# A change to a kernel

A Trainium2 kernel in raw Bass. Each change is traced through the code before it is run; then its result is given, and at the end why.

## The inputs

From the reference program:

~~~python
D_MODEL = 1024
BATCH = 1
SEQ = 256
DEPTH = 1
D_MIX = D_MODEL
ATTN_HEADS = 8
HEAD_DIM = 64
D_ATTN = ATTN_HEADS * HEAD_DIM
CONV_GROUPS = 8
D_CONV = D_MIX - D_ATTN
CONV_WIDTH = 3
IDX_HEADS = 8
IDX_DIM = 64
MAX_TOPK = 256
Q_BLOCK = 128
PEER_HEADS = 8
PEER_KEYS = 128
PEER_EXPERTS = PEER_KEYS * PEER_KEYS
PEER_HALF = 128
PEER_QDIM = 2 * PEER_HALF
PEER_TOPK = 16
EPS = 1e-6
SPLITS = [D_ATTN, D_ATTN, D_ATTN, D_CONV, D_CONV, D_CONV, IDX_HEADS * IDX_DIM, IDX_DIM, IDX_HEADS]
D_IN = sum(SPLITS)
DEPTH_2 = 2
N_Q_HEADS = 8
N_KV_HEADS = 2
ATTN_WIDTH = N_Q_HEADS * HEAD_DIM
KV_WIDTH = N_KV_HEADS * HEAD_DIM
WINDOW = 128
ATTN_BLOCK = 128
GMLP_GROUPS = 4
GMLP_GROUP_DIM = 128
GMLP_WIDTH = GMLP_GROUPS * GMLP_GROUP_DIM
CHUNK = 128
SPLITS_2 = (ATTN_WIDTH, KV_WIDTH, KV_WIDTH, ATTN_WIDTH,
          GMLP_WIDTH, GMLP_WIDTH, GMLP_WIDTH, D_MODEL, D_MODEL)
IN_WIDTH = sum(SPLITS_2)
ALPHA = (2 * DEPTH_2) ** 0.25
BETA = (8 * DEPTH_2) ** -0.25
LN_EPS = 1e-5
def setup_inputs(seed=0):
    out = dict(first_inputs(seed))
    for name, value in second_inputs(seed + 1).items():
        if name != "x":
            out[name + "_2"] = value
    return out
def setup_inputs(seed=0):
    import zlib
    import numpy as np
    out = dict(_drawn_inputs(seed))
    spreads = {}
    factors = {'norm2_w': 3.552,
     'q_norm_w': 8.0,
     'k_norm_w': 8.0,
     'conv_b': 8.0,
     'attn_out_norm_w': 4.049,
     'conv_out_norm_w': 4.512,
     'b_in_2': 8.0,
     'attn_sinks_2': 58.396,
     'gmlp_ln_g_2': 64.0,
     'gmlp_ln_b_2': 64.0,
     'b_spatial_2': 29.177,
     'b_out_2': 3.041}
    for name, (base, spread) in spreads.items():
        noise = np.random.default_rng([zlib.crc32(name.encode()), seed]).standard_normal(out[name].shape)
        drawn = base * np.exp(spread * noise) if base else spread * noise
        out[name] = __import__('jax').numpy.asarray(drawn.astype(out[name].dtype))
    for name, factor in factors.items():
        out[name] = (out[name] * factor).astype(out[name].dtype)
    return out
~~~

## The kernel

This version passes the check below. Parts that the changes do not touch are left out, as marked.

~~~python
from collections import namedtuple
from contextlib import ExitStack
import concourse.bass as bass
from concourse import mybir
ALU = mybir.AluOpType
ACT = mybir.ActivationFunctionType
AX = mybir.AxisListType.X
F32 = mybir.dt.float32
F32R = mybir.dt.float32r
I32 = mybir.dt.int32
U32 = mybir.dt.uint32
P = 128
T = 256
# ... lines 14 to 16 left out
HEADS, DH = 8, 64
# ... lines 18 to 21 left out
EXPERT_HEADS, KEYS, PICKS = 8, 128, 16
LAYERS = 2
# ... lines 24 to 39 left out
BQ, BK, BUG, BZG, BZA, BGA, BGG, BOUT, LNG, LNB, LCOLS = 0, 4, 5, 9, 13, 17, 25, 33, 41, 49, 57
# ... lines 41 to 60 left out
    for n, (name, at, width, chunks) in enumerate(units):
# ... lines 62 to 76 left out
    at = [0]
# ... lines 78 to 84 left out
def groups_of(g):
    sizes = [GROUP] * (PICKS // GROUP)
    if g == NT * EXPERT_HEADS - 1:
        sizes[-1:] = [2, 1, 1]
    at, out = 0, []
# ... lines 90 to 93 left out
LAST_PICK = NT * EXPERT_HEADS * PICKS - 1
# ... lines 95 to 101 left out
class Chain:
    def __init__(self, eng, sem, spare=None):
        self.eng, self.sem, self.base, self.n, self.spare = eng, sem, 0, 0, spare
# ... lines 105 to 107 left out
    def wait(self, back=0):
        self.eng.wait_ge(self.sem, self.base + self.n - back)
# ... lines 110 to 114 left out
    def enter(self, i, per):
        self.start = self.base + self.n
        self.base, self.n, self.per = i * per + self.start, 0, per
    def leave(self, trips):
        assert self.n == self.per, (self.n, self.per)
        self.base, self.n, self.spare = self.start + trips * self.per, 0, None
def build(nc, a, out):
    ctx = ExitStack()
    with ctx:
        def sb(name, shape, dt=F32):
            return ctx.enter_context(nc.sbuf_tensor(name, shape, dt))
        def sem(name):
            return ctx.enter_context(nc.semaphore(name))
        wring = sb("wring", [P, RING, WUNIT])
# ... lines 129 to 131 left out
        low_pairs = sb("low_pairs", [P, LOW_SLOTS, 2 * D])
        rows = sb("rows", [P, PAIRS, 2 * D])
        xT = sb("xT", [P, KC, T])
        hT = sb("hT", [P, KC, T])
        work = sb("work", [P, 8192])
        wsT = sb("wsT", [P, LAYERS * 4, P])
        pq = sb("pq", [P, 2, 2, T])
        sink = sb("sink", [P, LAYERS, HEADS])
        cols = sb("cols", [P, COLS])
        lcol = sb("lcol", [P, LAYERS, LCOLS])
        mod = sb("mod", [P, 48])
        gain = sb("gain", [P, KC])
        eps = sb("eps", [P, 2])
        ident = sb("ident", [P, P])
        ones = sb("ones", [P, P])
        mean = sb("mean", [P, P])
        blk = sb("blk", [P, P])
        rstd = sb("rstd", [P, T])
        smax = sb("smax", [P, NT, HEADS])
        ssum = sb("ssum", [P, NT, HEADS])
        ssink = sb("ssink", [P, NT, HEADS])
        warm = sb("warm", [P, 1])
        ystat = sb("ystat", [P, NT, 2])
        top8 = sb("top8", [P, NT, 8])
        bn = sb("bn", [P, NT, 6])
        mv = sb("mv", [P, NT, 2])
# ... lines 158 to 162 left out
                self.at += n
                assert self.at <= self.ap.shape[1]
                return self.ap[:, self.at - n:self.at]
        r1 = Area(flat)
        ada = r1.take(ADA_RING * D).rearrange("p (s d) -> p s d", s=ADA_RING)
        cbc = r1.take(D)
        sq = r1.take(KC * T).rearrange("p (c t) -> p c t", t=T)
        p_buf = [r1.take(HEADS * P), r1.take(HEADS * T)]
        pt_buf = [r1.take(HEADS * P), r1.take(HEADS * T)]
        cc = r1.take(HC * T).rearrange("p (c t) -> p c t", t=T)
        ytok = r1.take(NT * 512).rearrange("p (n f) -> p n f", n=NT)
        w1 = Area(work[:, :])
        iqT = w1.take(HC * T).rearrange("p (c t) -> p c t", t=T)
        ikT = w1.take(T)
        iw = w1.take(NT * HEADS).rearrange("p (n h) -> p n h", n=NT)
        qn = w1.take(HC * T).rearrange("p (c t) -> p c t", t=T)
        kn = w1.take(HC * T).rearrange("p (c t) -> p c t", t=T)
        v1 = w1.take(NT * 512).rearrange("p (n f) -> p n f", n=NT)
        score = [w1.take(P), w1.take(T)]
        left = [w1.take(P), w1.take(T)]
        keep = [w1.take(P), w1.take(T)]
        u = w1.take(HC * (T + 2)).rearrange("p (c t) -> p c t", t=T + 2)
        cb = w1.take(HC * T).rearrange("p (c t) -> p c t", t=T)
        yaT = iqT
        relu = p_buf
        w2 = Area(work[:, :])
        w2.take(4096)
        s_all = w2.take(NT * EXPERT_HEADS * 2 * KEYS).rearrange("p (g k) -> p g k", k=2 * KEYS)
        w3 = Area(work[:, :])
        diag = w3.take(PICKS * P).rearrange("p (j q) -> p j q", q=P)
        s_left = w3.take(2 * KEYS).rearrange("p (s k) -> p s k", s=2)
        half_top = w3.take(2 * PICKS).rearrange("p (s k) -> p s k", s=2)
        half_idx = w3.take(2 * PICKS).bitcast(U32).rearrange("p (s k) -> p s k", s=2)
        combo = w3.take(PICKS * PICKS)
        combo_left = w3.take(PICKS * PICKS)
        top = w3.take(PICKS)
        pos = w3.take(PICKS).bitcast(U32)
        place = w3.take(2 * PICKS).bitcast(U32).rearrange("p (s k) -> p s k", s=2)
        hit = w3.take(2 * PICKS * PICKS).rearrange("p (s k n) -> p s k n", s=2, n=PICKS)
        picked = w3.take(2 * PICKS).rearrange("p (s k) -> p s k", s=2)
        expert = [w3.take(PICKS).bitcast(I32) for _ in range(EXPERTS)]
        negtop = w3.take(1)
        gate = [w3.take(PICKS) for _ in range(EXPERTS)]
        gate_sum = [w3.take(1) for _ in range(EXPERTS)]
        gate_inv = [w3.take(1) for _ in range(EXPERTS)]
        dots = [w3.take(PICKS) for _ in range(2)]
        act_dots = [w3.take(PICKS) for _ in range(2)]
# ... lines 210 to 215 stand in the diff
        r4 = Area(flat)
        qT = r4.take(HC * T).rearrange("p (c t) -> p c t", t=T)
        kT = r4.take(T)
        v2 = r4.take(NT * P).rearrange("p (n f) -> p n f", n=NT)
        vg = r4.take(NT * 512).rearrange("p (n f) -> p n f", n=NT)
        p2 = r4.take(HEADS * (P + T))
        p2_buf = [p2[:, 0:HEADS * P], p2[:, HEADS * P:]]
        pt2 = r4.take(HEADS * (P + T))
        pt2_buf = [pt2[:, 0:HEADS * P], pt2[:, HEADS * P:]]
        za = r4.take(HC * T).rearrange("p (c t) -> p c t", t=T)
        ug = r4.take(HC * T).rearrange("p (c t) -> p c t", t=T)
        zg = r4.take(HC * T).rearrange("p (c t) -> p c t", t=T)
        ytok2 = r4.take(NT * 512).rearrange("p (n f) -> p n f", n=NT)
        sgg = p2[:, 0:KC * T].rearrange("p (c t) -> p c t", t=T)
        brow = r4.take(LAYERS * LROWS)[0:1].rearrange("o (l n) -> o l n", l=LAYERS)
        ya2T = qT
        sga = hT
        w4 = Area(work[:, :])
        xb = w4.take(KC * T).rearrange("p (c t) -> p c t", t=T)
        res = w4.take(KC * T).rearrange("p (c t) -> p c t", t=T)
        bias8 = w4.take(HEADS * T).rearrange("p (h k) -> p h k", k=T)
        sq2 = pt2[:, 0:KC * T].rearrange("p (c t) -> p c t", t=T)
        lnv = w4.take(LAYERS * 2 * 512).rearrange("p (l k f) -> p l k f", l=LAYERS, k=2)
        distance = rstd[:, :].bitcast(I32)
        def full(ap):
            return ap.bitcast(F32)
        pj = ctx.enter_context(nc.psum_tensor("pj", [P, 2, 512], F32))
        aux = ctx.enter_context(nc.psum_tensor("aux", [P, 6, 512], F32))
        peer_sum = [aux[:, 2 + 2 * t:4 + 2 * t, :].rearrange("p b n -> p (b n)") for t in range(NT)]
        h2_tok = [pj[:, :, :].rearrange("p b n -> p (b n)"), aux[:, 0:2, :].rearrange("p b n -> p (b n)")]
        x_loaded, c_loaded, cols_loaded, par_loaded = sem("x_loaded"), sem("c_loaded"), sem("cols_loaded"), sem("par_loaded")
        w_loaded = [sem(f"w_loaded{s}") for s in range(RING)]
        ada_loaded = [sem(f"ada_loaded{s}") for s in range(ADA_RING)]
        ada_used = sem("ada_used")
        pool_chain, dve_chain, act_chain = sem("pool_chain"), sem("dve_chain"), sem("act_chain")
        pool_spare, dve_spare, sp_spare = sem("pool_spare"), sem("dve_spare"), sem("sp_spare")
        const_ready = sem("const_ready")
        c_silu = sem("c_silu")
        squares = sem("squares")
        sums = sem("sums")
        h_weighted, rstd_ready, mod_ready = sem("h_weighted"), sem("rstd_ready"), sem("mod_ready")
        std_ready = sem("std_ready")
        h_ready = sem("h_ready")
        h_scaled = sem("h_scaled")
        proj = sem("proj")
        w_hi = {"a": sem("w_hi_act"), "p": sem("w_hi_pool")}
        w_lo = {"d": sem("w_lo_dve"), "p": sem("w_lo_pool")}
        h_split, mix_hi, mix_split = sem("h_split"), sem("mix_hi"), sem("mix_split")
        xh_ready, x_split = sem("xh_ready"), sem("x_split")
        y_hi, y_split, merged_hi, merged_split = sem("y_hi"), sem("y_split"), sem("merged_hi"), sem("merged_split")
        taken_act, taken_dve = sem("taken_act"), sem("taken_dve")
        idx_raw, idx_relu, idx_score, idx_causal, keep_ready = (
            sem("idx_raw"), sem("idx_relu"), sem("idx_score"), sem("idx_causal"), sem("keep_ready"))
        qk_sq, qk_sum, qk_std, qk_ready = sem("qk_sq"), sem("qk_sum"), sem("qk_std"), sem("qk_ready")
        u_ready, conv_y, conv_sq, conv_sum, conv_std, conv_done = (
            sem("u_ready"), sem("conv_y"), sem("conv_sq"), sem("conv_sum"), sem("conv_std"), sem("conv_done"))
        def at(l, per, k):
            return k if l is None else l * per + k
        names = ("logits", "negmax", "probs", "p_turned", "p_out", "summed", "y_ready",
                 "y_sq", "y_std", "y_turned", "y_done", "sink_in", "sink_exp")
        att1 = {s: sem(f"att1_{s}") for s in names}
        att2 = {s: sem(f"att2_{s}") for s in names}
        queries, queries_out = sem("queries"), sem("queries_out")
        expert_scores, scores_out = sem("expert_scores"), sem("scores_out")
        late_loaded = sem("late_loaded")
        h2_turned = sem("h2_turned")
        routed, gate_exp, dotted, dots_act, weighted, diag_ready = (
            sem("routed"), sem("gate_exp"), sem("dotted"), sem("dots_act"), sem("weighted"), sem("diag_ready"))
        pair_loaded = [sem(f"pair_loaded{s}") for s in range(SLOTS)]
        pair_used = sem("pair_used")
        x_ready = sem("x_ready")
        bias_iota, bias_lin, bias_ready = sem("bias_iota"), sem("bias_lin"), sem("bias_ready")
        vn_ready, vn_std, vn_stat = sem("vn_ready"), sem("vn_std"), sem("vn_stat")
        mixed, yg_ready, gated = sem("mixed"), sem("yg_ready"), sem("gated")
        xb_ready = sem("xb_ready")
# ... lines 291 to 296 stand in the diff
        OWN_2 = ["a"] * (4 + 1 + 1 + NT + 4 + 4 + 4 + 8 + 8) + ["d"] * 24
        M1, M2 = len(OWN_1), len(OWN_2)
        assert len(BANKS_1) % 2 == 0 and len(BANKS_2) % 2 == 0
        def seats(banks):
            out, m = [], 0
            for b, n in enumerate(banks):
                out += [(b, j, m, m + n) for j in range(n)]
                m += n
            return out
        SEATS_1, SEATS_2 = seats(BANKS_1), seats(BANKS_2)
        assert len(SEATS_1) == M1 and len(SEATS_2) == M2
        def chunk_out(m, l=None, width=T):
            b, j, _, _ = (SEATS_1 if l is None else SEATS_2)[m]
            return pj[:, b % 2, j * T:j * T + width]
        def chunk_wait(eng, m, l=None):
            if l is None:
                eng.wait_ge(proj, SEATS_1[m][3])
            else:
                eng.wait_ge(proj, l * M2 + (M1 + SEATS_2[m][3]))
        def done(units, token_major):
            n, out = 0, []
            for name, at, width, _ in units:
                for j in range(width // P):
                    if name not in token_major:
                        n += 1
                        out.append(n)
                    else:
                        n += NT if at and j == 0 else 0
                        out.append(n if at else n + 1)
                n += name == "idx"
            return out
        DONE_1 = done(UNITS_1[:MIX_UNITS], ("v",))
        DONE_2 = done(UNITS_2, ("vg",))
        assert DONE_1[-1] == M1 and DONE_2[-1] == M2
        A1, D1 = OWN_1.count("a"), OWN_1.count("d")
        A2, D2 = OWN_2.count("a"), OWN_2.count("d")
        def bank_free(pe, m, l=None):
            own, at_ = (OWN_1, SEATS_1) if l is None else (OWN_2, SEATS_2)
            b, j, first, _ = at_[m]
            if j == 0 and b >= 2:
                last = at_[first - 1][2]
                who = own[last - 1]
                n = own[:last].count(who)
                taken_ = {"a": taken_act, "d": taken_dve}[who]
                if l is None:
                    pe.wait_ge(taken_, n)
                else:
                    pe.wait_ge(taken_, l * {"a": A2, "d": D2}[who] + {"a": A1, "d": D1}[who] + n)
# ... lines 345 to 417 left out
        def _(sp):
# ... lines 419 to 435 left out
                            sp.wait_ge(proj, DONE_1[last_piece(was, PIECES_1)] + 1)
                    elif UNITS_1[was][0] == "wq":
                        sp.wait_ge(queries, UNITS_1[was][1] // P + 2)
                    else:
                        sp.wait_ge(expert_scores, UNITS_1[was][1] // (2 * KEYS) + 2)
                if n:
                    load_unit(n)
                for k in ADA_AFTER.get(n, ()):
                    load_ada(k)
            sp.wait_ge(queries, 2 * EXPERT_HEADS)
            sp.wait_ge(expert_scores, EXPERT_HEADS)
            with sp.Fori(0, LAYERS) as l:
                for n, (name, at, width, chunks) in enumerate(UNITS_2):
                    slot = (N1 + n) % RING
                    if n == 1:
                        sp.wait_ge(pair_loaded[LAST_PICK % SLOTS], 16 * (LAST_PICK // SLOTS + 1))
                        sp.sem_inc(sp_spare)
                    if n >= RING:
                        last = last_piece(n - RING, PIECES_2)
                        if last and PIECES_2[last - 1].unit == n - RING and LO_2[last - 1] != LO_2[last]:
                            split_wait(sp, last - 1, l)
                            sp.sem_inc(sp_spare)
                        split_wait(sp, last, l)
                    else:
                        k = last_piece(n - RING + N2, PIECES_2)
                        who = LO_2[k]
                        sp.wait_ge(w_lo[who], l * LO_2.count(who) + (LO_1.count(who) - LO_2[k + 1:].count(who)))
                    sp.dma_start(wring[:, slot, 0:width * chunks],
                                 a["w2"][bass.ds(l, 1), :, AT_2[n]:AT_2[n + 1]].rearrange("o p n -> (o p) n")).then_inc(w_loaded[slot], 16)
            sp.wait_ge(x_ready, KC * (1 + LAYERS))
            sp.dma_start(out.rearrange("c p t -> p c t"), xT[:, :, :]).then_inc(stored, 16)
            sp.wait_ge(stored, 16)
        @block.gpsimd
        def _(pool):
            chain = Chain(pool, pool_chain)
            spare = pool_spare
            pool.memset(eps[:, 0:1], RMS_EPS).then_inc(const_ready, 1)
            pool.memset(eps[:, 1:2], LN_EPS).then_inc(const_ready, 1)
            pool.memset(ones[:, :], 1.0).then_inc(const_ready, 1)
            pool.memset(mean[:, :], 1.0 / D).then_inc(const_ready, 1)
            chain.link(pool.memset(ident[:, :], 0.0))
            pool.affine_select(out=ident[:, :], in_=ident[:, :], compare_op=ALU.not_equal, fill=1.0, base=0,
                               pattern=[[-1, P]], channel_multiplier=1).then_inc(const_ready, 1)
            chain.link(pool.memset(blk[:, :], 1.0))
            pool.affine_select(out=blk[:, 0:DH], in_=blk[:, 0:DH], compare_op=ALU.is_ge, fill=0.0, base=DH - 1,
                               pattern=[[0, DH]], channel_multiplier=-1).then_inc(const_ready, 1)
            pool.affine_select(out=blk[:, DH:], in_=blk[:, DH:], compare_op=ALU.is_ge, fill=0.0, base=-DH,
# ... lines 483 to 488 stand in the diff
                pool.tensor_tensor(hT[:, c, :], hT[:, c, :], rstd[:, :], ALU.mult).then_inc(h_scaled, 1)
            for n in range(4, 12):
                split_lo(pool, "p", n)
            for t in range(NT):
                pool.wait_ge(idx_score, t + 1)
                pool.affine_select(out=score[t], in_=score[t], compare_op=ALU.is_ge, fill=LOW, base=t * P,
                                   pattern=[[-1, (t + 1) * P]], channel_multiplier=1).then_inc(idx_causal, 1)
# ... lines 496 to 508 stand in the diff
                    n = g * PICKS + j
                    if n >= SLOTS:
                        pool.wait_ge(pair_used, n - SLOTS + 1)
                    pool.indirect_dma_start(
# ... lines 513 to 518 stand in the diff
                                          base=P, pattern=[[0, HEADS], [-1, T]], channel_multiplier=1))
            pool.affine_select(out=bias8[:, :, :], in_=bias8[:, :, :], compare_op=ALU.is_ge, fill=MASKED,
                               base=-1, pattern=[[0, HEADS], [1, T]], channel_multiplier=-1).then_inc(bias_ready, 1)
            pool.wait_ge(pair_used, LOW_PICKS)
            with pool.Fori(0, LAYERS) as l:
                split_hi(pool, 0, l)
                split_lo(pool, "p", 0, l)
                split_hi(pool, 3, l)
                pool.wait_ge(x_ready, l * KC + KC)
                pool.wait_ge(taken_dve, l * D2 + D1)
                pool.sem_inc(spare)
                for c in range(KC):
                    ins = pool.tensor_scalar(xb[:, c, :], xT[:, c, :], ALPHA, None, ALU.mult)
                    ins.then_inc(xb_ready, 1)
                for n in range(14, 22, 2):
                    split_hi(pool, n, l)
                for n in range(38, 58):
                    split_lo(pool, "p", n, l)
        @block.scalar
        def _(act):
            chain = Chain(act, act_chain)
            act.dma_start(cbc, a["c"].partition_broadcast(P).rearrange("p o d -> p (o d)")).then_inc(c_loaded, 16)
            act.dma_start(cols[:, :], a["cols"]).then_inc(cols_loaded, 16)
            act.wait_ge(c_loaded, 16)
            nc.scalar.activation(cbc, cbc, ACT.Silu).then_inc(c_silu, 1)
            act.wait_ge(x_loaded, 16)
            for c in range(KC):
                nc.scalar.activation(sq[:, c, :], xT[:, c, :], ACT.Square).then_inc(squares, 1)
            act.wait_ge(cols_loaded, 16)
            for c in range(KC):
                nc.scalar.activation(hT[:, c, :], xT[:, c, :], ACT.Copy, scale=cols[:, N1W + c:N1W + c + 1]).then_inc(h_weighted, 1)
            act.wait_ge(const_ready, 2)
            act.wait_ge(sums, 1)
            nc.scalar.activation(rstd[:, :], aux[:, 0, 0:T], ACT.Sqrt, bias=eps[:, 0:1], scale=1.0 / D).then_inc(std_ready, 1)
            rounded = [0]
            def round_to(n, l=None):
                for k in range(rounded[0], n):
                    if l is None or HI_2[k] == "a":
                        split_hi(act, k, l)
                rounded[0] = n
            for c in range(KC):
                if 2 * c == UNIT_0_AFTER:
                    round_to(2)
                act.wait_ge(h_scaled, c + 1)
                act.wait_ge(mod_ready, 2 * c + 2)
                for h in (xh, hT):
                    ins = nc.scalar.activation(h[:, c, :], hT[:, c, :], ACT.Identity, bias=mod[:, c:c + 1], scale=gain[:, c:c + 1])
                ins.then_inc(h_ready, 1)
            round_to(PRING)
# ... lines 568 to 574 stand in the diff
                taken[0] += 1
                chunk_wait(act, m, l)
                if sq_to is not None:
                    nc.scalar.activation(sq_to, chunk_out(m, l, width), ACT.Square).then_inc(qk_sq, 1)
                nc.scalar.activation(dst, chunk_out(m, l, width), func, **kw).then_inc(taken_act, 1)
            for c in range(4):
                take(iqT[:, c, :])
                if c % 2:
                    round_to(6 + c // 2)
            take(ikT)
            take(iw[:, :, :].rearrange("p n h -> p (n h)"), width=NT * HEADS)
            round_to(9)
            for b in range(6):
                act.wait_ge(idx_raw, b + 1)
                dst = relu[0][:, b * 512:(b + 1) * 512] if b < 2 else relu[1][:, (b - 2) * 512:(b - 1) * 512]
                nc.scalar.activation(dst, aux[:, b, :], ACT.Relu).then_inc(idx_relu, 1)
            for c in range(4):
                take(qn[:, c, :], sq_to=sq[:, c, :])
                if c % 2:
                    round_to(c + 10)
            for c in range(4):
                take(kn[:, c, :], sq_to=sq[:, 4 + c, :])
                if c % 2:
                    round_to(c + 14)
            def qk_root(n):
                for b in range(2):
                    act.wait_ge(qk_sum, 2 * n + b + 1)
                    nc.scalar.activation(sq[:, 4 * n + 2 * b:4 * n + 2 * b + 2, :].rearrange("p c t -> p (c t)"),
                                         aux[:, 2 * n + b, :], ACT.Sqrt, bias=eps[:, 0:1], scale=1.0 / DH).then_inc(qk_std, 1)
            qk_root(0)
            for t in range(NT):
                take(v1[:, t, :], width=512)
                round_to(19 + 2 * t)
            qk_root(1)
            for c in range(4):
                take(cc[:, c, :])
                if c % 2:
                    round_to(c + 22)
            def exps(s, buf, t, l=None):
                act.wait_ge(s["negmax"], at(l, NT, t + 1))
                for h in range(HEADS):
                    nc.scalar.activation(probs(buf, t, h), probs(buf, t, h), ACT.Exp, bias=smax[:, t, h:h + 1],
                                         accum_out=ssum[:, t, h:h + 1]).then_inc(s["probs"], 1)
            def p_out(s, buf, t, l=None):
                for k in range(t + 1):
                    for hh in range(2):
                        b = 2 * t + 2 * k + hh
                        act.wait_ge(s["p_turned"], at(l, 6, b + 1))
# ... lines 623 to 660 left out
                if c in (1, 3):
                    round_to(c + 34)
            act.wait_ge(sums, 2)
            nc.scalar.activation(rstd[:, :], aux[:, 5, 0:T], ACT.Sqrt, bias=eps[:, 0:1], scale=1.0 / D).then_inc(std_ready, 1)
            for c in range(KC):
                act.wait_ge(h_scaled, KC + c + 1)
                nc.scalar.activation(hT[:, c, :], hT[:, c, :], ACT.Identity, bias=mod[:, 3 * KC + c:3 * KC + c + 1]).then_inc(h_ready, 1)
            def score_query(h):
                for s in range(2):
                    act.wait_ge(queries, 2 * h + s + 1)
                    if h >= 2:
                        act.wait_ge(expert_scores, h - 1)
                    nc.scalar.copy(pq[:, h % 2, s, :], aux[:, 4 + s, 0:T]).then_inc(queries_out, 1)
            def score_out(h):
                act.wait_ge(expert_scores, h + 1)
                nc.scalar.copy(s_all[:, h::EXPERT_HEADS, :], aux[:, h % 2, :].rearrange("p (n k) -> p n k", n=NT)).then_inc(scores_out, 1)
            def gate_exps(g):
                act.wait_ge(routed, g + 1)
                nc.scalar.activation(gate[g % EXPERTS], top, ACT.Exp, bias=negtop, accum_out=gate_sum[g % EXPERTS]).then_inc(gate_exp, 1)
            for h in range(AHEAD + 1):
                score_query(h)
                score_out(h)
                if h:
                    gate_exps(h - 1)
            for g in range(NT * EXPERT_HEADS):
                for k, (first, size) in enumerate(groups_of(g)):
                    some = slice(first, first + size)
                    act.wait_ge(dotted, g * PICKS + first + size)
                    nc.scalar.activation(act_dots[g % 2][:, some], dots[g % 2][:, some], ACT.Gelu_apprx_tanh).then_inc(dots_act, 1)
                    act.wait_ge(weighted, GROUPS_BEFORE[g] + k + 1)
                    for j in range(first, first + size):
                        if g:
                            act.wait_ge(pair_used, (g - 1) * PICKS + j + 1)
                        nc.scalar.activation(diag[:, j, :], ident[:, :], ACT.Copy, scale=weight[g % 2][:, j:j + 1]).then_inc(diag_ready, 1)
                    h = g + AHEAD + 1
                    if h < EXPERT_HEADS and k == 1:
                        score_query(h)
                    if h < EXPERT_HEADS and k == 2:
                        score_out(h)
                if g + AHEAD < NT * EXPERT_HEADS:
                    gate_exps(g + AHEAD)
            act.wait_ge(pair_used, LOW_PICKS)
            act.dma_start(brow.rearrange("o l n -> o (l n)"), a["brow"]).then_inc(late_loaded, 16)
            act.wait_ge(routed, NT * EXPERT_HEADS)
            act.dma_start(lnv.rearrange("p l k f -> p (l k f)"),
                          a["lnv"].partition_broadcast(P).rearrange("p o d -> p (o d)")).then_inc(late_loaded, 16)
            def input_hi(l):
# ... lines 708 to 713 stand in the diff
                def col(n):
                    return lcol[:, bass.ds(l, 1), n:n + 1].rearrange("p o n -> p (o n)")
                rounded[0] = 0
                round_to(PRING, l)
                for c in range(4):
                    take(qT[:, c, :], ACT.Identity, l, bias=col(BQ + c))
                    if c % 2:
                        round_to(c + 5, l)
                take(kT, ACT.Identity, l, bias=col(BK))
                round_to(9, l)
                take(v2[:, :, :].rearrange("p n f -> p (n f)"), ACT.Copy, l)
                round_to(10, l)
                for t in range(NT):
                    take(vg[:, t, :], ACT.Gelu, l, width=512)
                    round_to(12 + 2 * t, l)
                for c in range(4):
                    take(ug[:, c, :], ACT.Gelu, l, bias=col(BUG + c))
                    if c % 2:
                        round_to(c + 15, l)
                for t in range(NT):
                    exps(att2, p2_buf, t, l)
                for t in range(NT):
                    act.wait_ge(att2["sink_in"], l * NT + (t + 1))
                    nc.scalar.activation(ssink[:, t, :], ssink[:, t, :], ACT.Exp).then_inc(att2["sink_exp"], 1)
                for c in range(4):
                    take(zg[:, c, :], ACT.Silu, l, bias=col(BZG + c))
                    if c % 2:
                        round_to(c + 19, l)
                for t in range(NT):
                    p_out(att2, pt2_buf, t, l)
                for c in range(4):
                    take(za[:, c, :], ACT.Silu, l, bias=col(BZA + c))
                    if c % 2:
                        round_to(c + 23, l)
                for t in range(NT):
                    act.wait_ge(vn_stat, l * NT + (t + 1))
                    nc.scalar.activation(mv[:, t, 1:2], mv[:, t, 1:2], ACT.Sqrt, bias=eps[:, 1:2]).then_inc(vn_std, 1)
                for c in range(KC):
                    take(sga[:, c, :], ACT.Sigmoid, l, bias=col(BGA + c))
                    if c % 2:
                        round_to(c + 27, l)
                for c in range(KC - 2):
                    take(sgg[:, c, :], ACT.Sigmoid, l, bias=col(BGG + c))
                    if c % 2:
                        round_to(c + 35, l)
                act.wait_ge(att2["y_done"], l * NT + NT)
                chunk_wait(act, A2 - 1, l)
# ... lines 761 to 792 left out
        def _(pe):
# ... lines 794 to 953 left out
            def sum_pair(t, n):
                pe.wait_ge(diag_ready, n + 1)
                for c in range(KC):
                    ins = mm(peer_sum[t][:, c * P:(c + 1) * P], pair(n)[:, D + c * P:D + (c + 1) * P], diag[:, n % PICKS, :],
                             start=(n % (EXPERT_HEADS * PICKS) == 0 and c % 4 == 0), stop=False, skip_group_check=True)
# ... lines 959 to 965 left out
            for g in range(NT * EXPERT_HEADS):
# ... lines 967 to 969 left out
                for k, (first, size) in enumerate(groups_of(g)):
                    for j in range(first, first + size):
                        sum_pair(g // EXPERT_HEADS, g * PICKS + j)
# ... lines 973 to 977 left out
            with pe.Fori(0, LAYERS) as l:
                chunk[0], piece[0] = 0, 0
                pe.wait_ge(const_ready, 10)
                def bias_row(n, width):
                    return brow[:, bass.ds(l, 1), n:n + width].rearrange("o l n -> o (l n)")
# ... lines 983 to 1006 left out
                for t in range(NT):
                    pe.wait_ge(vn_ready, l * NT + (t + 1))
                    for g in range(4):
                        o = aux[:, 4 + t, g * P:(g + 1) * P]
                        mm(o, vg[:, t, g * P:(g + 1) * P], wsT[:, bass.ds(l * 4 + g, 1), :].rearrange("p o t -> p (o t)"), start=True, stop=False)
# ... lines 1012 to 1029 left out
        def _(dve):
# ... lines 1031 to 1147 left out
            base = 4 + 2 + 4 + 4 + NT
            for c in range(HC):
                dve.wait_ge(taken_act, base + 8 + c + 1)
# ... lines 1151 to 1208 left out
            def route_pairs(g):
                chain.link(v.tensor_tensor(combo.rearrange("p (k n) -> p k n", n=PICKS),
                                           half_top[:, 0, :].unsqueeze(2).broadcast_to([P, PICKS, PICKS]),
                                           half_top[:, 1, :].unsqueeze(1).broadcast_to([P, PICKS, PICKS]), ALU.add))
# ... lines 1213 to 1216 left out
            def route_experts(g):
                chain.mark(v.tensor_scalar(place[:, 0, :], pos, 4, None, ALU.logical_shift_right))
                chain.link(v.tensor_scalar(place[:, 1, :], pos, PICKS - 1, None, ALU.bitwise_and))
                rows_ = hit.rearrange("p s k n -> p (s k) n")
                chain.link(v.tensor_tensor(rows_, count16[:, :].unsqueeze(1).broadcast_to([P, 2 * PICKS, PICKS]),
                                           flat2(place).unsqueeze(2).broadcast_to([P, 2 * PICKS, PICKS]), ALU.is_equal))
                chain.link(v.tensor_tensor(hit, hit, half_idx.unsqueeze(2).broadcast_to([P, 2, PICKS, PICKS]), ALU.mult))
                chain.link(v.tensor_reduce(flat2(picked), rows_, AX, ALU.add))
                if g >= EXPERTS:
                    dve.wait_ge(pair_used, (g - EXPERTS + 1) * PICKS)
                v.scalar_tensor_tensor(expert[g % EXPERTS], picked[:, 0, :], float(KEYS), picked[:, 1, :], ALU.mult, ALU.add).then_inc(routed, 1)
            def route(g):
                route_halves(g)
                route_pairs(g)
                route_experts(g)
            def dot(g, j):
                n = g * PICKS + j
                dve.wait_ge(pair_loaded[n % SLOTS], 16 * (n // SLOTS + 1))
                row = pair(n)[:, 0:D]
                v.tensor_tensor_reduce(row, row, h2_tok[g // EXPERT_HEADS], 1.0, 0.0, ALU.mult, ALU.add,
                                       dots[g % 2][:, j:j + 1]).then_inc(dotted, 1)
            def weigh(g, k, first, size):
                some = slice(first, first + size)
                dve.wait_ge(dots_act, GROUPS_BEFORE[g] + k + 1)
                v.scalar_tensor_tensor(weight[g % 2][:, some], act_dots[g % 2][:, some], gate_inv[g % EXPERTS], gate[g % EXPERTS][:, some],
                                       ALU.mult, ALU.mult).then_inc(weighted, 1)
            def join(t):
                for c in range(KC):
                    x = xT[:, c, t * P:(t + 1) * P]
                    ins = v.scalar_tensor_tensor(x, peer_sum[t][:, c * P:(c + 1) * P], mod[:, 5 * KC + c:5 * KC + c + 1], x, ALU.mult, ALU.add)
                    if t:
                        ins.then_inc(x_ready, 1)
            for g in range(AHEAD):
                route(g)
            for g in range(NT * EXPERT_HEADS):
                t, nxt = g // EXPERT_HEADS, g + AHEAD
                if g % EXPERT_HEADS == 0:
                    dve.wait_ge(h2_turned, t + 1)
                dve.wait_ge(gate_exp, g + 1)
                chain.link(v.reciprocal(gate_inv[g % EXPERTS], gate_sum[g % EXPERTS]))
                for k, (first, size) in enumerate(groups_of(g)):
                    for j in range(first, first + size):
                        dot(g, j)
                    weigh(g, k, first, size)
                    if nxt < NT * EXPERT_HEADS:
                        if k == 0:
                            route_halves(nxt)
                        if k == 1:
                            route_pairs(nxt)
                        if k == 2:
                            route_experts(nxt)
                    elif g == NT * EXPERT_HEADS - 1 and k == 2:
                        dve.wait_ge(bias_iota, 1)
                        for h in range(HEADS):
                            v.tensor_scalar(bias8[:, h, :], distance, -(2.0 ** -(h + 1)) / ATT_SCALE, None, ALU.mult).then_inc(bias_lin, 1)
# ... lines 1272 to 1277 stand in the diff
                chain.enter(l, LAYER_STEPS)
                chain.spare = spare
                def taken(n):
                    dve.wait_ge(taken_act, l * A2 + (A1 + n))
                def col(n):
                    return lcol[:, bass.ds(l, 1), n:n + 1].rearrange("p o n -> p (o n)")
                lowered[0] = 1
                def merged_low(c):
                    dve.wait_ge(merged_hi, l * KC + (c + 1))
                    v.tensor_tensor(xl[:, c, :], sga[:, c, :], full(xh[:, c, :]), ALU.subtract).then_inc(merged_split, 1)
                low_to(1, l)
                for c in range(KC):
                    dve.wait_ge(xh_ready, l * KC + (c + 1))
                    v.tensor_tensor(xl[:, c, :], xT[:, c, :], full(xh[:, c, :]), ALU.subtract).then_inc(x_split, 1)
                low_to(12, l)
                for t in range(NT):
                    taken(6 + t + 1)
                    chain.link(v.bn_stats(bn[:, t, :], vg[:, t, :]))
                    v.bn_aggr(mv[:, t, :], bn[:, t, :]).then_inc(vn_stat, 1)
                low_to(14, l)
                dve.wait_ge(bias_ready, 1)
                for t in range(NT):
                    mask_logits(att2, p2_buf, lambda t, h: bias8[:, h, (NT - 1 - t) * P:], t, l)
                    sk = sink[:, bass.ds(l, 1), :].rearrange("p o h -> p (o h)")
                    chain.link(v.tensor_tensor(smax[:, t, :], smax[:, t, :], sk, ALU.max))
                    v.tensor_scalar(smax[:, t, :], smax[:, t, :], -1.0, None, ALU.mult).then_inc(att2["negmax"], 1)
                    dve.wait_ge(att2["negmax"], l * NT + (t + 1))
                    v.tensor_tensor(ssink[:, t, :], smax[:, t, :], sk, ALU.add).then_inc(att2["sink_in"], 1)
                    low_to(16 + 2 * t, l)
                low_to(26, l)
                for t in range(NT):
                    dve.wait_ge(att2["sink_exp"], l * NT + (t + 1))
                    chain.link(v.tensor_tensor(ssum[:, t, :], ssum[:, t, :], ssink[:, t, :], ALU.add))
                    over_sums(att2, ytok2, t, l).then_inc(att2["y_ready"], 1)
                low_to(28, l)
                for t in range(NT):
                    dve.wait_ge(vn_std, l * NT + (t + 1))
                    chain.link(v.reciprocal(mv[:, t, 1:2], mv[:, t, 1:2]))
                    chain.link(v.tensor_scalar(vg[:, t, :], vg[:, t, :], mv[:, t, 0:1], mv[:, t, 1:2], ALU.subtract, ALU.mult))
                    chain.link(v.tensor_tensor(vg[:, t, :], vg[:, t, :], lnv[:, bass.ds(l, 1), 0, :].rearrange("p o f -> p (o f)"), ALU.mult))
                    v.tensor_tensor(vg[:, t, :], vg[:, t, :], lnv[:, bass.ds(l, 1), 1, :].rearrange("p o f -> p (o f)"), ALU.add) \
                        .then_inc(vn_ready, 1)
                taken(8 + 8)
                chain.link(v.tensor_tensor(ug.rearrange("p c t -> p (c t)"), ug.rearrange("p c t -> p (c t)"), zg.rearrange("p c t -> p (c t)"), ALU.mult))
                low_to(32, l)
                taken(8 + 12)
                for t in range(NT):
# ... lines 1325 to 1366 left out
def kernel(**inputs):
# ... lines 1368 to 1373 left out
        for name, at, width, chunks in plan:
# ... lines 1375 to 1388 left out
    arrays = {
# ... lines 1390 to 1396 left out
        "peer_uv": np.concatenate([x["peer_u"], x["peer_v"]], 1),
# ... lines 1398 to 1406 left out
        "lcol": np.stack([np.concatenate([col(z) for z in (b2[l][order], b2[l][512:640], cut(b2[l], "ug", 512), cut(b2[l], "zg", 512),
# ... lines 1408 to 1420 left out
~~~

## The check

Each version is built for the chip and then run in the instruction-level simulator with its race detector on. The run must end, and the outputs must be finite and agree with the reference within bounds. A version can fail by a data race, a semaphore race, a deadlock, NaN or inf, wrong values, a read of memory that it has not written, or a refusal by the build. The simulator fills memory that was never written with NaN and refuses most reads of bytes that still belong to an earlier tile.

## Change 1, to the kernel above

~~~diff
--- before.py
+++ after.py
@@ -210,6 +210,7 @@
         weight = [w3.take(PICKS) for _ in range(2)]
         assert w3.at <= 4096
         count16 = sb("count16", [P, PICKS], I32)
+        first_rows = sb("first_rows", [P, 1], I32)
         def pair(n):
             k = n % SLOTS
             return rows[:, k, :] if k < PAIRS else low_pairs[:, k - PAIRS, :]
@@ -291,6 +292,7 @@
         means, centred, centred_sq, variances, ln_std, ln_scaled = (
             sem("means"), sem("centred"), sem("centred_sq"), sem("variances"), sem("ln_std"), sem("ln_scaled"))
         stored = sem("stored")
+        rows_listed, lcol_loaded = sem("rows_listed"), sem("lcol_loaded")
         BANKS_1 = [2] * 3 + [2, 1, 1] + [2] * 2 + [1] * NT + [2] * 6 + [2] * 4
         BANKS_2 = [2] * 2 + [1] * 2 + [1] * NT + [2] * 6 + [2] * 8 + [2] * 12
         OWN_1 = ["a"] * (4 + 2 + 4 + 4 + NT + 4 + 4 + 4) + ["d"] * 8
@@ -483,6 +485,7 @@
                                pattern=[[0, DH]], channel_multiplier=1).then_inc(const_ready, 1)
             pool.iota(count16[:, :], pattern=[[1, PICKS]], base=0, channel_multiplier=0).then_inc(const_ready, 1)
             pool.memset(u[:, :, 0:2], 0.0).then_inc(const_ready, 1)
+            pool.iota(first_rows[:, :], pattern=[[0, 1]], base=0, channel_multiplier=1).then_inc(rows_listed, 1)
             pool.wait_ge(rstd_ready, 1)
             for c in range(KC):
                 pool.wait_ge(h_weighted, c + 1)
@@ -496,13 +499,17 @@
                 split_lo(pool, "p", 12 + t)
             for n in range(14, LO_1.rindex("p") + 1):
                 split_lo(pool, "p", n)
-            pool.wait_ge(par_loaded, 48)
+            pool.wait_ge(par_loaded, 32)
             pool.affine_select(out=wsT[:, :, :], in_=wsT[:, :, :], compare_op=ALU.is_ge, fill=0.0, base=0,
                                pattern=[[0, LAYERS * 4], [1, P]], channel_multiplier=-1).then_inc(const_ready, 1)
             base = 4 + 2 + 4 + 4 + NT
             for c in range(HC):
                 pool.wait_ge(taken_act, base + 4 + c + 1)
                 pool.tensor_tensor(u[:, c, 2:], u[:, c, 2:], cc[:, c, :], ALU.mult).then_inc(u_ready, 1)
+            pool.wait_ge(rows_listed, 1)
+            pool.indirect_dma_start(
+                out=lcol[:, :, :].rearrange("p l n -> p (l n)"), out_offset=None, in_=a["lcol"].rearrange("p l n -> p (l n)"),
+                in_offset=bass.IndirectOffsetOnAxis(ap=first_rows[:, :], axis=0)).then_inc(lcol_loaded, 16)
             for g in range(NT * EXPERT_HEADS):
                 pool.wait_ge(routed, g + 1)
                 for j in range(PICKS):
@@ -513,6 +520,7 @@
                         out=pair(n), out_offset=None, in_=a["peer_uv"],
                         in_offset=bass.IndirectOffsetOnAxis(ap=expert[g % EXPERTS][:, j:j + 1], axis=0)) \
                         .then_inc(pair_loaded[n % SLOTS], 16)
+            pool.wait_ge(lcol_loaded, 16)
             pool.iota(distance, pattern=[[-1, T]], base=P, channel_multiplier=1).then_inc(bias_iota, 1)
             pool.wait_ge(bias_lin, HEADS)
             chain.link(pool.affine_select(out=bias8[:, :, :], in_=bias8[:, :, :], compare_op=ALU.is_ge, fill=MASKED,
@@ -568,7 +576,6 @@
             act.dma_start(wsT[:, :, :], a["wsT"].rearrange("g s t -> s g t")).then_inc(par_loaded, 16)
             act.dma_start(sink[:, :, :].rearrange("p l h -> p (l h)"),
                           a["sink"].partition_broadcast(P).rearrange("p o d -> p (o d)")).then_inc(par_loaded, 16)
-            act.dma_start(lcol[:, :, :], a["lcol"]).then_inc(par_loaded, 16)
             taken = [0]
             def take(dst, func=ACT.Copy, l=None, width=T, sq_to=None, **kw):
                 m = taken[0]
@@ -708,6 +715,7 @@
                 for c in range(KC):
                     act.wait_ge(x_ready, l * KC + (c + 1))
                     nc.scalar.copy(xh[:, c, :], xT[:, c, :]).then_inc(xh_ready, 1)
+            act.wait_ge(lcol_loaded, 16)
             input_hi(0)
             with act.Fori(0, LAYERS) as l:
                 taken[0] = 0
@@ -1272,6 +1280,7 @@
                 if g == EXPERT_HEADS + 1:
                     dve.wait_ge(pair_used, EXPERT_HEADS * PICKS)
                     join(0)
+            dve.wait_ge(lcol_loaded, 16)
             dve.wait_ge(pair_used, LAST_PICK + 1)
             join(1)
             with dve.Fori(0, LAYERS) as l:
~~~

### Trace

**Step 1. The hunks in order.**
- `first_rows`: new SBUF tensor [128, 1] int32, 4 bytes per partition.
- `rows_listed`, `lcol_loaded`: two new semaphores.
- New `pool.iota(first_rows...)` after the memset of `u`, incrementing `rows_listed` by 1.
- GpSimd's wait on `par_loaded` goes from 48 to 32.
- New wait on `rows_listed`, then an indirect DMA from `a["lcol"]` into `lcol`, adding 16 to `lcol_loaded`, after the `u_ready` loop.
- GpSimd waits `lcol_loaded >= 16` before the `distance` iota.
- ScalarE loses its direct load of `lcol`, which carried `par_loaded` += 16.
- ScalarE waits `lcol_loaded >= 16` before `input_hi(0)`; VectorE does so before `join(1)`.

**Step 2. The index tensor.** `pool.iota(first_rows[:, :], pattern=[[0, 1]], base=0, channel_multiplier=1)` produces base + 1*p + 0, for one element per partition: partition 0 gets 0, partition 64 gets 64, partition 127 gets 127. The dtype is int32, as is the `expert` index used by the existing gathers. `first_rows` has its own allocation by `sb(...)`, so nothing in `work` or `flat` overlays it. It has one writer and one reader.

**Step 3. Can the gather read the indices too early?** The descriptors for a DMA on the GpSimd queue are written by Q7 cores, and the Trainium skill's GPSIMD reference says that consecutive Pool instructions are no barrier between those cores. Program order alone would be insufficient. The code has `.then_inc(rows_listed, 1)` on the iota itself and `pool.wait_ge(rows_listed, 1)` directly before the gather. The only increment is 1 and the only threshold is 1, so the wait means that the iota has completed.

**Step 4. Does the iota disturb the `const_ready` count?** It uses `rows_listed` instead. The printed increments of `const_ready` are two for `eps`, then `ones`, `mean`, `ident`, two for `blk`, `count16`, `u`, and later `wsT`: ten. PE's `pe.wait_ge(const_ready, 10)` still has exactly that total, with `wsT` last.

**Step 5. `par_loaded` after the removal.** The remaining ScalarE DMAs are `wsT` (+16) and `sink` (+16), a total of 32. A question is whether 32 can be met with one of them unfinished. Each contributes at most 16, so 32 requires both complete, even though the DMAs themselves finish in any order. The affine_select on `wsT` is therefore still covered, and so is `sink`.

A second question is whether another engine still asks for 48, which would now never arrive. No printed line outside the changed one waits on `par_loaded`. Parts of the PE and VectorE blocks are left out, so this cannot be closed by inspection there. The printed consumers do not need such a wait: PE reads `wsT` after `const_ready` 10. VectorE reads `sink` after `dve.wait_ge(bias_ready, 1)`, which GpSimd raises well after its `par_loaded` wait.

**Step 6. Shapes and addresses of the gather.** The removed line copied `a["lcol"]` directly into `lcol[:, :, :]`, of shape [128, 2, 57], and the source has the same three dimensions. Flattened, both are [128, 114]: 114 float32, or 456 bytes per row. The offset applies on axis 0 of the flattened source, where one row is 114 elements. Partition 0 gets row 0 at element 0, partition 64 gets row 64 at element 7296, partition 127 gets row 127 at element 14478, ending at 14592 = 128 * 114. No row lies out of bounds. Destination position l * 57 + n holds source position l * 57 + n, the same layout as before.

The destination takes its partitions from dim 0 and a contiguous run from dim 1. No transpose, cast or accumulation is involved: both sides were copied before by a ScalarE-issued DMA, which cannot cast. An indirect DMA belongs to GpSimd by the Trainium skill's DMA page. A 456-byte run is below the line-rate size, a matter of speed only.

**Step 7. Who reads `lcol` before the data lands?** ScalarE reads it through `col(n)` inside `act.Fori`, first at `take(qT[:, c, :], ACT.Identity, l, bias=col(BQ + c))`. The wait stands before `input_hi(0)`, thus before the loop. VectorE defines its `col(n)` inside `dve.Fori`, and `dve.wait_ge(lcol_loaded, 16)` precedes that loop. The printed part of the GpSimd layer loop does not read `lcol`. Only one DMA increments `lcol_loaded`, so 16 stands for all sixteen engine completions and no pair gather can fill it. The tensor is never rewritten, hence layer trip 1 reads the same bytes at l = 1.

**Step 8. Could a new wait deadlock?** GpSimd reaches the gather after `taken_act >= base + 4 + c + 1`, with base = 16, so the last threshold is 24. ScalarE makes those increments in its first-network work, long before its own `lcol_loaded` wait. VectorE's wait comes after all groups have been dotted; those dots need pair gathers issued after the `lcol` gather on the same queue. When VectorE or ScalarE gets there, the `lcol` DMA is issued already, and its completion depends on no engine. GpSimd's wait before `distance` follows its issue of 256 pair gathers and needs only that DMA; VectorE later waits `bias_iota`, which then arrives.

**Step 9. The pair gathers behind it.** At g = 0, j = 0 the first waits for `routed >= 1` and uses `pair_loaded[0]`; the new DMA shares neither semaphore nor destination. A middle one, n = 128, waits `pair_used >= 129 - SLOTS`; the last, n = 255, waits `256 - SLOTS`. None changes. Queue completion order between the `lcol` gather and these is never assumed.

**Step 10. Resources.** SBUF grows by 4 bytes per partition, before any padding, and two semaphores are added. The totals depend on `RING`, `SLOTS` and other constants in left-out lines, so neither sum can be formed.

**Step 11. Weighing.** The riskiest new access is the indirect read of `first_rows` by the gather, closed by `pool.wait_ge(rows_listed, 1)`; the next is ScalarE's first `col(BQ + c)`, closed by `act.wait_ge(lcol_loaded, 16)`. The replaced count of 32 matches the two remaining loads. What remains open is an unseen wait for 48 or an unseen resource limit, and neither is supported by a printed line. The forecast is that the version passes.

Verdict before the run: it passes the check (chance of passing: 90 in 100).

### Result

The version passed the check. It also gave the right result on a Trainium2 chip.

## Why change 1 passed

A near version was refused by the build:

~~~text
AssertionError: indirect_dma_start: the indexed AP [[2048, 16384], [1, 16]] (in_ when in_offset is given, out when out_offset is given) must be contiguous. The chip reads each indexed row at base + index * (product of the sizes after the offset axis) and ignores the AP's strides. Index a contiguous view instead, for example flatten the tensor and multiply the indices by the real row stride.
  line 1427, in kernel: build(nc, aps, out)
  line 471, in build: @block.gpsimd
  line 511, in _: pool.indirect_dma_start(
~~~

From that version to this one (the hunks that bear on the fault; 7 others are left out):

~~~diff
--- before.py
+++ after.py
@@ -510,6 +509,6 @@
             pool.wait_ge(rows_listed, 1)
             pool.indirect_dma_start(
-                out=first_part[:, :], out_offset=None, in_=a["peer_uv"][:, 0:PICKS],
-                in_offset=bass.IndirectOffsetOnAxis(ap=first_rows[:, :], axis=0)).then_inc(first_loaded, 16)
+                out=lcol[:, :, :].rearrange("p l n -> p (l n)"), out_offset=None, in_=a["lcol"].rearrange("p l n -> p (l n)"),
+                in_offset=bass.IndirectOffsetOnAxis(ap=first_rows[:, :], axis=0)).then_inc(lcol_loaded, 16)
             for g in range(NT * EXPERT_HEADS):
                 pool.wait_ge(routed, g + 1)
~~~

The easiest place to break is the source view of the new gather. The message states the rule: each indexed row is read at base + index * (product of the sizes after the offset axis), and the AP's strides are ignored.

In the near version, `in_=a["peer_uv"][:, 0:PICKS]` is the AP [[2048, 16384], [1, 16]]. The real row stride is 2048, but the product after axis 0 is 16. Index 1 would have been read at element 16 instead of 2048, so the build refused it.

Here `in_=a["lcol"].rearrange("p l n -> p (l n)")` covers whole rows of 2 * 57 = 114 elements, and the row stride is also 114. Index 127 starts at 14478 and its row ends at 14592, the size of the tensor. Index p therefore fetches row p, which is what the removed direct load put in partition p.

The existing gather from `a["peer_uv"]` takes full rows of 2048, so the same rule holds there. The indices are safe because `pool.wait_ge(rows_listed, 1)` stands before the gather; the GPSIMD page says consecutive Pool instructions are no barrier between cores.

The trace in hindsight. The forecast was right. Step 6 decided it: it recounted the row as 114 elements and the last row as 14478 to 14592, which makes stride and size product equal. It did not ask what a strided source would do, so the contiguity rule itself came only from the message. Steps 5 and 10 rested partly on left-out lines: an unseen wait for 48 on `par_loaded`, and the SBUF and semaphore totals. The passing build and run settle both for the check, and the right result on the chip agrees.

To carry over. When a direct load is replaced by an indirect one, compare the indexed view's real row stride with the product of its sizes after the offset axis. A column slice of a wider tensor fails this, while a flattened view of whole rows passes.
